# A change to a kernel

A Trainium2 kernel in raw Bass. Each change is traced through the code before it is run; then its result is given, and at the end why.

## The inputs

From the reference program:

~~~python
D_MODEL = 1024
BATCH = 1
SEQ = 512
DEPTH = 1
CHUNK = 64
HEAD_DIM = 64
D_A = 384
HEADS_A = D_A // HEAD_DIM
D_B = 256
HEADS_B = D_B // HEAD_DIM
D_C = 384
HEADS_C = D_C // HEAD_DIM
D_MIX = D_A + D_B + D_C
IN_COLS = 2 * D_A + 3 * D_B + 2 * D_C
CONV_A_WIDTH = 31
CONV_B_WIDTH = 3
SG_BLOCK = 128
PEER_HEADS = 8
D_KEY = 256
N_KEYS = 128
N_EXPERTS = N_KEYS * N_KEYS
TOPK = 16
PEER_BLOCK = 128
PLE_DIM = 256
EPS = 1e-6
D_MIX_2 = D_MODEL
SB_HEADS = 8
SB_HEAD_DIM = 64
SB_WIDTH = SB_HEADS * SB_HEAD_DIM
POOL_WINDOWS = (2, 4, 8, 16)
POOL_GROUPS = len(POOL_WINDOWS)
POOL_WIDTH = D_MIX_2 - SB_WIDTH
POOL_GROUP_DIM = POOL_WIDTH // POOL_GROUPS
IN_PROJ_COLS = 3 * SB_WIDTH + POOL_WIDTH
Q_BLOCK = 128
N_MEM = 256
MEM_HEADS = 4
MEM_HEAD_DIM = D_MODEL // MEM_HEADS
N_EXPERTS_2 = 32
TOP_K = 4
D_FF = D_MODEL
SWIGLU_LIMIT = 7.0
SWIGLU_ALPHA = 1.702
MOE_BLOCK = 128
RMS_EPS = 1e-5
_drawn_inputs = setup_inputs
def setup_inputs(seed=0):
    out = dict(first_inputs(seed))
    for name, value in second_inputs(seed + 1).items():
        if name != "x":
            out[name + "_2"] = value
    return out
def setup_inputs(seed=0):
    import zlib
    import numpy as np
    out = dict(_drawn_inputs(seed))
    spreads = {}
    factors = {'ln_c_b': 2.682,
     'g_mem_q_2': 2.695,
     'b_expert_in_2': 8.0,
     'b_expert_out_2': 8.0,
     'ln_a_b': 2.706,
     'g_ple': 2.695,
     'g_ffn': 3.083}
    for name, (base, spread) in spreads.items():
        noise = np.random.default_rng([zlib.crc32(name.encode()), seed]).standard_normal(out[name].shape)
        drawn = base * np.exp(spread * noise) if base else spread * noise
        out[name] = jnp.asarray(drawn.astype(out[name].dtype))
    for name, factor in factors.items():
        out[name] = (out[name] * factor).astype(out[name].dtype)
    return out
~~~

## The kernel

This version passes the check below. Parts that the changes do not touch are left out, as marked.

~~~python
from contextlib import ExitStack
from itertools import chain
import numpy as np
import concourse.bass as bass
from concourse import mybir
ALU = mybir.AluOpType
ACT = mybir.ActivationFunctionType
F32 = mybir.dt.float32
BF16 = mybir.dt.bfloat16
F16 = mybir.dt.float16
I32 = mybir.dt.int32
U32 = mybir.dt.uint32
AX = mybir.AxisListType.X
P = 128
S = 512
D = 1024
NT = S // P
# ... lines 18 to 25 left out
PH = 8
NK = 128
TOPK = 16
# ... lines 29 to 36 left out
NE = 32
EK = 4
FF = 1024
EPS1, EPS2 = 1e-6, 1e-5
CHUNK = 4096
NOVER = 29
NBO = 32
# ... lines 44 to 46 left out
def capacity(p):
    return 64 + 32 * (p < 16) + 32 * (p < 3) + 32 * (p == NE - 1)
LONG = (3, 4, 5, 0, 6, 7, 8, 1, 9, 10, 11, 2, 12, 13, 14)
ORDER = [NE - 1] + [p for i, p in enumerate(LONG) for p in (p, 16 + i)]
# ... lines 51 to 97 left out
def build(nc, t, out):
    ctx = ExitStack()
    with ctx:
# ... lines 101 to 106 left out
        tok = arena[:, 4 * CHUNK:5 * CHUNK].rearrange("p (t d) -> p t d", t=NT)
# ... lines 108 to 115 left out
        bank = ctx.enter_context(nc.psum_tensor("banks", [P, 8, NC], F32))
        def const(name, lo=0, hi=None):
            o, w = _C[name]
            return cst[:, o + lo:o + (w if hi is None else hi)]
# ... lines 120 to 126 left out
        pe_done = sem("pe_done")
        dve_done = sem("dve_done")
# ... lines 129 to 137 left out
        def steps(eng, labels):
            s = Steps(at[eng], labels)
            at[eng] = s.end()
            return s
# ... lines 142 to 149 left out
        nth = [place[0:i + 1].count(place[i]) for i in range(len(chunks))]
        def chunk_view(i):
            _, k, n = chunks[i]
# ... lines 153 to 156 left out
        def wait_chunk(eng, i):
            eng.wait_ge(chunk_in[place[i]], 16 * nth[i])
        def over(x, n, p=P):
            return x.rearrange("p (g o) -> p g o", o=1).to_broadcast([p, x.shape[1], n])
        class Projection:
# ... lines 162 to 176 left out
            def product(self, eng, i, n):
# ... lines 178 to 184 left out
                mm.then_inc(pe_done, 1)
            def turn(self, eng, i):
                eng.wait_ge(dve_done, self.dv["scale", i])
                for n in range(2):
# ... lines 189 to 191 left out
                    mm.then_inc(pe_done, 1)
            def square(self, eng, i):
# ... lines 194 to 196 left out
                nc.scalar.activation(stat[:, 8 + i:9 + i], stat[:, i:i + 1], ACT.Sqrt, scale=1.0 / D,
                                     bias=const("eps", self.eps_col, self.eps_col + 1)).then_inc(act_done, 1)
            def add(self, eng, i, n):
                eng.wait_ge(pe_done, self.pe["p", i, n])
# ... lines 201 to 209 left out
            def out(self, eng, i):
                for n in range(2):
                    eng.wait_ge(pe_done, self.pe["t", i, n])
                    nc.vector.tensor_copy(self.dstT[:, 4 * n:4 * n + 4, i * P:(i + 1) * P],
                                          bank[:, self.turns[i][n], :].rearrange("p (k m) -> p k m", k=4)).then_inc(dve_done, 1)
        def region(lo, n):
            return X[:, lo:lo + n]
# ... lines 217 to 242 left out
        dvl = []
# ... lines 244 to 248 left out
        dv = steps("dve", dvl)
        with nc.Block() as block:
            @block.sync
            def _(sp):
# ... lines 253 to 260 left out
            def _(eng):
                for i in range(NT):
                    eng.wait_ge(x_in[i], 16)
                    nc.scalar.activation(tok[:, i, :], h[:, i, :], ACT.Square, accum_out=stat[:, i:i + 1]).then_inc(act_done, 1)
# ... lines 265 to 267 left out
                    nc.scalar.activation(stat[:, 4 + i:5 + i], stat[:, i:i + 1], ACT.Sqrt, scale=1.0 / D,
                                         bias=const("eps", 0, 1)).then_inc(act_done, 1)
            @block.vector
            def _(eng):
                gain = param("g_mix")
                for i in range(NT + 1):
                    if i < NT:
# ... lines 275 to 278 left out
                        nc.vector.tensor_scalar(tok[:, i, :], h[:, i, :], rstd, None, ALU.mult).then_inc(dve_done, 1)
                    if i == 1:
                        eng.wait_ge(param_in, 16)
                    if i:
                        for hf in range(2):
                            eng.wait_ge(pe_done, pe["t", i - 1, hf])
                            nc.vector.tensor_tensor(aT[:, 4 * hf:4 * hf + 4, (i - 1) * P:i * P],
                                                    bank[:, 2 * (i - 1) + hf, :].rearrange("p (k m) -> p k m", k=4),
                                                    over(gain[:, 4 * hf:4 * hf + 4], P), ALU.mult).then_inc(dve_done, 1)
            @block.tensor
            def _(eng):
                for i in range(NT):
                    eng.wait_ge(dve_done, dv["scale", i])
                    for hf in range(2):
# ... lines 293 to 295 left out
                        mm.then_inc(pe_done, 1)
# ... lines 297 to 311 left out
        dv = steps("dve", [("pad", c) for c in range(TA)] + [("glu", c) for c in range(TA)]
                   + [x for k in range(WA) for x in V_LN.get(k, []) + [("tap", k, c) for c in range(TA)]]
                   + [("am", 0), ("am", 1), ("ar", 0), ("as", 0), ("u1", 0), ("u2", 0)] + [("u1", 1, i) for i in range(TC)] + [("u2", 1)]
                   + [("ar", 1, 0), ("ar", 1, 1), ("as", 1, 0), ("ar", 1, 2), ("as", 1, 1), ("as", 1, 2)])
# ... lines 316 to 328 left out
        def mixer_sync(sp):
# ... lines 330 to 334 left out
            for c in range(5):
                sp.wait_ge(pe_done, pe["z", max(j for j in range(NJ) if jobs[j][0] == c)])
                load_chunk(sp, C_IN + c + 4)
            projection.sync(sp)
            sp.wait_ge(pe_done, pe["mix", TC - 1])
            sp.wait_ge(dve_done, dv["tap", WA - 1, TA - 1])
            sp.dma_start(keysT[:, :, :], t["sub_keys_T"][:, :, :]).then_inc(late_in, 16)
        def mixer_scalar(eng):
            for j, (_, _, c, tt) in enumerate(jobs):
                eng.wait_ge(pe_done, pe["z", j])
# ... lines 345 to 359 left out
            eng.wait_ge(pe_done, pe["av", 0])
            nc.scalar.activation(zT[:, VAL:VAL + TA, FIRST], bank[:, 3, 0:TA * P].rearrange("p (c m) -> p c m", c=TA), ACT.Sqrt,
                                 bias=const("eps", 0, 1)).then_inc(act_done, 1)
# ... lines 363 to 370 left out
            for c in range(TA):
                eng.wait_ge(pe_done, pe["av", 1, c])
                nc.scalar.activation(zT[:, VAL + c, OTHERS], bank[:, 4 + c, 0:S - P], ACT.Sqrt,
                                     bias=const("eps", 0, 1)).then_inc(act_done, 1)
# ... lines 375 to 377 left out
        def mixer_vector(eng):
            def v_norm(k):
                if k == 19:
# ... lines 381 to 385 left out
                    nc.vector.tensor_tensor(v24, v24, over(m24, HD), ALU.subtract).then_inc(dve_done, 1)
# ... lines 387 to 389 left out
                if k == 25:
# ... lines 391 to 393 left out
                    nc.vector.tensor_tensor(v24, v24, over(r24, HD), ALU.mult).then_inc(dve_done, 1)
# ... lines 395 to 420 left out
            eng.wait_ge(pe_done, pe["am"])
# ... lines 422 to 427 left out
            eng.wait_ge(pe_done, pe["mix", TC - 1])
# ... lines 429 to 453 left out
        def mixer_tensor(eng):
            for j, (c, col, ch, tt) in enumerate(jobs):
# ... lines 456 to 467 left out
                mm.then_inc(pe_done, 1)
            def mix(i):
# ... lines 470 to 475 left out
                mm.then_inc(pe_done, 1)
# ... lines 477 to 480 left out
            mm.then_inc(pe_done, 1)
# ... lines 482 to 488 left out
            mm.then_inc(pe_done, 1)
# ... lines 490 to 492 left out
            for c in range(TA):
                nc.tensor.matmul(bank[:, 4 + c, 0:S - P], const("bones"), zT[:, GATE + c, OTHERS], start=True, stop=True).then_inc(pe_done, 1)
        def mixer_gpsimd(eng):
# ... lines 496 to 505 left out
            for k in range(WB):
                for c in range(TB):
                    w = param("conv_b_w", c * WB + k, c * WB + k + 1)
                    eng.tensor_scalar(dst[k][:, c, :], yb_in[:, c, k:k + S], w, None, ALU.mult).then_inc(pool_done, 1)
# ... lines 510 to 518 left out
        GK = PH * TOPK
        PAIR = 2
        HALF = P // 2
        BLOCK = P // 4
        HT = GK // 2
# ... lines 524 to 548 left out
        hot = region(o + 512, 2 * TOPK * TOPK)
        spare3 = sb("spare3", [P, 3 * D // 2])
        cand = spare3[:, 992:992 + TOPK * TOPK]
        which = spare3[:, 1248:1248 + TOPK]
# ... lines 553 to 586 left out
        for tt in range(NT):
# ... lines 588 to 652 left out
        for i, (pair, _, rest) in enumerate(Q_PAIRS):
# ... lines 654 to 712 left out
        LAST = PASSES - 1
# ... lines 714 to 807 left out
        mx, nmx, rs, ri = ([stat[:, 96 + 8 * i:104 + 8 * i]] + [stat[:, 66 + 4 * i:70 + 4 * i]] * LAST for i in range(4))
        POOL_AT = 1
        pel, acl, dvl, pol = [], [], [], []
# ... lines 811 to 994 left out
        for tt in range(NT):
# ... lines 996 to 1216 left out
        def early_pe(eng, s):
# ... lines 1218 to 1273 left out
            def squares(name, ks):
                for k in ks:
# ... lines 1276 to 1278 left out
                    mm = nc.tensor.matmul(bank[:, b, 0:WS[s]], const("ones"), sqs[s][k], start=k % 4 == 0, stop=k % 4 == 3)
# ... lines 1280 to 1393 left out
        def early_act(eng, s):
# ... lines 1395 to 1418 left out
            def softplus(g):
# ... lines 1420 to 1427 left out
                nc.scalar.activation(x, x, ACT.Ln, bias=const("ones", 0, 1)).then_inc(mid_act, did("act", ("ln", s, g)))
# ... lines 1429 to 1472 left out
            for n, name in enumerate(("psum", "ssum")):
                eng.wait_ge(*when("pe", (name, s)))
                nc.scalar.activation(dev[s][n], bank[:, placed_in[name, s], 0:WS[s]], ACT.Sqrt, scale=1.0 / S,
                                     bias=const("eps", 1, 2)).then_inc(mid_act, did("act", (name[0] + "sd", s)))
# ... lines 1477 to 1617 left out
        def softmax_dve(eng, s):
            for j in range(2 * len(TILES[s])):
# ... lines 1620 to 1622 left out
                nc.vector.tensor_reduce(mx[s][:, 2 * j:2 * j + 2], of_k(bank[:, placed_in[use], :], 2), AX, ALU.max)\
                  .then_inc(mid_dve, did("dve", ("mx", s, j)))
                eng.wait_ge(*when("dve", ("mx", s, j)))
                nc.vector.tensor_scalar(nmx[s][:, 2 * j:2 * j + 2], mx[s][:, 2 * j:2 * j + 2], -SCALE, None, ALU.mult)\
                  .then_inc(mid_dve, did("dve", ("ng", s, j)))
        def shares_dve(eng, s):
# ... lines 1629 to 1633 left out
            for j in range(n):
                pr = prob[s][:, j // 2, j % 2 * 2:j % 2 * 2 + 2, :]
                nc.vector.tensor_tensor(pr, pr, over(ri[s][:, 2 * j:2 * j + 2], NMEM), ALU.mult).then_inc(mid_dve, did("dve", ("p", s, j)))
# ... lines 1637 to 1681 left out
        with nc.Block() as block:
            @block.sync
            def _(sp):
                mixer_sync(sp)
                sp.wait_ge(dve_done, projection.dv["scale", NT - 1])
                sp.dma_start(xn_dram[P:S, :].rearrange("(t p) d -> p t d", p=P), rows[:, 1:NT, :]).then_inc(rows_out, 16)
# ... lines 1688 to 1696 left out
            def _(eng):
                mixer_gpsimd(eng)
                between = Aside(chain(mid_gpsimd(eng, 0), mid_gpsimd(eng, 1)))
                for tt in range(NT):
                    for k in range(GK):
# ... lines 1702 to 1708 left out
                        elif place_of[n] in (0, 1):
                            eng.wait_ge(pe_done, projection.pe["p", 3, 0])
                        elif place_of[n] in (2, 3, 5):
                            eng.wait_ge(pe_done, projection.pe["p", 3, 1])
# ... lines 1713 to 1725 left out
            def _(eng):
                def find(tt, hd):
# ... lines 1728 to 1764 left out
                    nc.vector.tensor_tensor(hot3, over(cf, TOPK), iota16, ALU.is_equal).then_inc(top, 1)
                    yield
                    eng.wait_ge(top, at_["hot"])
# ... lines 1768 to 1774 left out
                    if tt:
                        nth = (tt - 1) * PH + hd
                        if nth:
                            eng.wait_ge(index_spread, 16 * nth)
                        nc.vector.scalar_tensor_tensor(out=which, in0=ef[:, 0:TOPK], scalar=float(NK), in1=ef[:, TOPK:2 * TOPK],
# ... lines 1780 to 1784 left out
                    for q in range(4):
                        g, lo = q // 2, q % 2
                        src = slice(g * HALF, (g + 1) * HALF)
                        nc.vector.scalar_tensor_tensor(out=spread[lo * HALF:(lo + 1) * HALF, :, g], in0=ef[src, lo * 8:lo * 8 + 8],
                                                       scalar=float(NK), in1=ef[src, TOPK + lo * 8:TOPK + lo * 8 + 8],
                                                       op0=ALU.mult, op1=ALU.add).then_inc(top, 1)
                        yield
                def weigh(tt, h0, h1):
# ... lines 1793 to 1800 left out
                    if tt:
                        part = ce[:, h0:h1, :]
                        nc.vector.tensor_tensor(part, part, over(sm[:, PH + h0:PH + h1], TOPK), ALU.mult).then_inc(top, 1)
# ... lines 1804 to 1806 left out
                    for q in range(4):
                        g, lo = q // 2, q % 2
                        src = slice(g * HALF, (g + 1) * HALF)
                        nc.vector.tensor_tensor(spread[lo * HALF:(lo + 1) * HALF, :, :, g], ce[src, h0:h1, lo * 8:lo * 8 + 8],
                                                over(sm[src, PH + h0:PH + h1], 8, HALF), ALU.mult).then_inc(top, 1)
# ... lines 1812 to 1831 left out
                nc.vector.tensor_tensor(ident4, const("iota", 0, BLOCK), const("emod", 0, BLOCK), ALU.is_equal).then_inc(ident2_ok, 1)
# ... lines 1833 to 1841 left out
                for _ in range(length(START[0])):
# ... lines 1843 to 1851 left out
                for _ in opening:
# ... lines 1853 to 1856 left out
                for tt in range(NT):
                    for k in range(GK):
# ... lines 1859 to 1871 left out
                        for _ in range(steps_by(n + 1) - steps_by(n)):
# ... lines 1873 to 1881 left out
            def _(eng):
                def exponentials(item):
                    _, tt, h0, h1 = item
# ... lines 1885 to 1909 left out
                for g in range(2, AHEAD + 1):
# ... lines 1911 to 1914 left out
                    if g == 2:
                        eng.wait_ge(pe_done, projection.pe["p", 3, 1])
# ... lines 1917 to 1932 left out
                def spread_out():
                    heads, nth = 0, 0
# ... lines 1935 to 1989 left out
            def _(eng):
# ... lines 1991 to 2053 left out
                for pair in range(NT * GK // PAIR):
# ... lines 2055 to 2059 left out
                    for half in range(2):
                        for g in range(PAIR):
                            if tt:
                                lo, width = (2 * (k // HT) + g + 2 * half) % 4 * BLOCK, BLOCK
                                first, last = k % HT == 0, k % HT == HT - PAIR
                            else:
                                lo, width = g * HALF, HALF
                                first, last = k == 0, k == GK - PAIR
                            mm = nc.tensor.matmul(bank[lo:lo + width, sum_bank[tt] + half, :], diag[:, (n + g) % NDIAG, 0:width],
                                                  places[place_of[n + g]][:, D + half * NC:D + (half + 1) * NC],
                                                  start=first, stop=last, skip_group_check=True)
# ... lines 2071 to 2077 left out
        lgT = region(o, P)
        o += P
        lg = region(o, NT * NE).rearrange("p (t e) -> p t e", t=NT)
# ... lines 2081 to 2085 left out
        tf = region(o, NT * 8).rearrange("p (t k) -> p t k", t=NT)
        o += NT * 8
        oh, oh2 = (extra[:, lo:lo + NT * EK * NE].rearrange("p (t k e) -> p t k e", t=NT, k=EK) for lo in (384, 896))
        Mf = region(o, NT * NE).rearrange("p (t e) -> p t e", t=NT)
        o += NT * NE
        M = region(o, NT * NE // 2).bitcast(BF16).rearrange("p (t e) -> p t e", t=NT)
        o += NT * NE // 2
        lt16 = region(o, P // 2).bitcast(BF16)
        ones16 = region(o + P // 2, P // 2).bitcast(BF16)
# ... lines 2095 to 2105 stand in the diff
        o += NE * NE
        key, pos, cntf, cape, spare, nb2, bend2, bst2 = (region(o + i * NE, NE) for i in range(8))
        o += 8 * NE
        oge = region(o, NE * MAXO).rearrange("p (e j) -> p e j", e=NE)
        o += NE * MAXO
        NPAIR = NT * EK
        rsel, psel, caps, beyond, rowa, r2, r64, q2, b2sel, base1, base2, gap = (region(o + i * NPAIR, NPAIR) for i in range(12))
# ... lines 2113 to 2118 stand in the diff
        gk = small(0, NPAIR)
        srow = small(16, NPAIR, I32)
        posf = small(32, NE)
        expert_at = small(64, NE, I32)
        slots = small(96, NE, I32)
        blk2f = small(128, NBO + 1)
        blk2 = small(161, NBO + 1, I32)
        slots2 = small(194, NBO + 1, I32, 64)
        hot = sb("hot", [3 * NE, NE], BF16)
# ... lines 2128 to 2142 left out
        parts = [[(0, 64)] + ([(64, capacity(p) - 64)] if capacity(p) > 64 else []) for p in ORDER]
        pieces = [sum(nrows // 32 for x in parts[0:i] for _, nrows in x[1:]) for i in range(NE + 1)]
        seconds = [sum(len(x) - 1 for x in parts[0:i]) for i in range(NE + 1)]
# ... lines 2146 to 2170 left out
        def placed(s, c):
            return SLOTS[(6 * s + c) % 9]
        def loads(s, c):
            return 16 * ((6 * s + c) // 9 + 1)
# ... lines 2175 to 2190 stand in the diff
            with eng.Fori(0, NBO // BATCH) as batch:
                with eng.If(batch * BATCH < n):
                    with eng.Fori(0, BATCH) as i:
                        b = batch * BATCH + i
# ... lines 2195 to 2201 left out
        with nc.Block() as block:
            @block.sync
            def _(sp):
                for s, p in enumerate(ORDER):
                    if s == 0:
                        e6 = 0
                    else:
# ... lines 2209 to 2215 stand in the diff
                        if i == 5:
                            sp.wait_ge(pool_done, po["midc"])
                        if i == 7:
                            sp.wait_ge(rows_in, 16)
                        if i == 8:
                            sp.wait_ge(pe_done, pe["slots2"])
# ... lines 2222 to 2233 left out
                for i in range(3):
                    sp.wait_ge(w_loaded[i], 16 * 22)
                for c in range(6):
                    sp.wait_ge(w_loaded[placed(NE, c)], n * 16 + loads(NE, c) - 16)
# ... lines 2238 to 2245 stand in the diff
                    eng.indirect_dma_start(xg[0:cap, :], None, moe_dram, bass.IndirectOffsetOnAxis(ap=slots[0:cap, p:p + 1], axis=0))\
                       .then_inc(rows_in, 16)
                eng.wait_ge(dve_done, dv["slots2"])
                def body(b):
                    eng.wait_ge(x_t, b * 2 + 2 * NE)
                    eng.sem_inc(pool_turn, 1)
                    eng.tensor_copy(curs[:, :], slots2[:, bass.ds(b, 1)]).then_inc(curs_ready, 1)
# ... lines 2253 to 2258 left out
            def _(eng):
# ... lines 2260 to 2264 left out
                mm.then_inc(pe_done, 1)
                eng.wait_ge(dve_done, dv["lgT"])
                nc.tensor.transpose(bank[:, 1, 0:P], lgT, ident).then_inc(pe_done, 1)
                eng.wait_ge(dve_done, dv["M"])
                for j in range(NT):
                    mm = nc.tensor.matmul(bank[:, 2, 0:NE], ones16, M[:, j, :], start=j == 0, stop=j == NT - 1)
                mm.then_inc(pe_done, 1)
                for tt in range(NT):
                    for j in range(tt + 1):
# ... lines 2274 to 2283 stand in the diff
                        yield slice(n * nrows, (n + 1) * nrows), n * width, width
                def transpose_rows(cap, i):
                    for k in range(4):
                        mm = nc.tensor.transpose(bank[:, XB + i, k * P:k * P + cap], xg[0:cap, (4 * i + k) * P:(4 * i + k + 1) * P],
# ... lines 2288 to 2316 left out
                for i in range(2):
                    transpose_rows(capacity(ORDER[0]), i)
                for s, p in enumerate(ORDER):
                    w = [slot(placed(s, c)) for c in range(6)]
                    one_hot = hot[:, p:p + 1].to_broadcast([3 * NE, 64])
                    nth = [s + 1, seconds[s] + 1]
                    last = len(parts[s]) - 1
                    eng.wait_ge(x_e, 2 * s + 2)
                    for c in range(4):
                        b_, col, done = ((GB, 0, gate_done), (UB, FF, up_done))[c // 2]
                        eng.wait_ge(w_loaded[placed(s, c)], loads(s, c))
                        for i, (r0, nrows) in enumerate(parts[s]):
                            if c == 2 and i == 1:
                                after(eng, y_out[1], seconds[s])
                            mm = into(b_[i], r0, nrows, c, w[c])
                            if i == last:
# ... lines 2333 to 2339 stand in the diff
                                                      start=c2 == 0, stop=c2 == NPAIR - 1)
                            mm.then_inc(pe_done, 1)
                    if s + 1 < NE:
                        eng.wait_ge(rows_in, 16 * (s + 2))
                        transpose_rows(capacity(ORDER[s + 1]), 0)
                    if s == 0:
                        eng.wait_ge(dve_done, dv["slots2"])
                    eng.wait_ge(act_ok[0], 2 * s + 1)
                    transpose_act(0, 0)
                    if s + 1 < NE:
                        transpose_rows(capacity(ORDER[s + 1]), 1)
# ... lines 2351 to 2360 left out
                    else:
                        eng.wait_ge(act_ok[1], pieces[s + 1])
                        for q in range(parts[s][1][1] // 32):
# ... lines 2364 to 2369 left out
                    if last:
                        nrows = parts[s][1][1]
# ... lines 2372 to 2401 left out
            def _(eng):
                eng.wait_ge(dve_done, dv["tsub"])
                nc.scalar.activation(tv[:, :, EK:2 * EK], tv[:, :, EK:2 * EK], ACT.Exp).then_inc(act_done, 1)
                def copy_rows(cap, count):
                    eng.wait_ge(x_t, count)
                    nc.scalar.activation(xT[:, 4:8, 0:cap], bank[:, XB + 1, :].rearrange("p (k m) -> p k m", k=4)[:, :, 0:cap],
                                         ACT.Copy).then_inc(x_e, 1)
                def sigmoid(i, nrows, nth):
                    width = D * nrows // P
                    eng.wait_ge(gate_ok[i], nth)
                    nc.scalar.activation(act_[i][:, 0:width], gsb_[i][:, 0:width], ACT.Sigmoid, scale=1.702).then_inc(sig_ok[i], 1)
                def copy_act(i, q, nth):
                    eng.wait_ge(h_t[i], nth)
                    nc.scalar.activation(piece(hT[i], q), piece(bank[:, HB[q], :], q), ACT.Copy).then_inc(h_e[i], 1)
                def store(i, nrows, nth, row):
                    width = D * nrows // P
                    eng.wait_ge(y_done[i], nth)
                    nc.scalar.activation(ysb[i][:, 0:width], bank[:, YB[i], 0:width], ACT.Copy).then_inc(y_out[i], 1)
                    eng.wait_ge(y_out[i], nth)
# ... lines 2421 to 2424 left out
                copy_rows(capacity(ORDER[0]), 2)
                for s, p in enumerate(ORDER):
                    nth = [s + 1, seconds[s] + 1]
                    for i, (_, nrows) in enumerate(parts[s]):
                        sigmoid(i, nrows, nth[i])
                    for q in range(2):
                        copy_act(0, q, 2 * s + q + 1)
                    if s + 1 < NE:
                        copy_rows(capacity(ORDER[s + 1]), 2 * (s + 2))
                    if len(parts[s]) > 1:
                        for q in range(parts[s][1][1] // 32):
                            copy_act(1, q, pieces[s] + q + 1)
                    for i, (r0, nrows) in enumerate(parts[s]):
                        store(i, nrows, nth[i], p * P + r0)
                def body(b):
                    copy_rows(64, b * 2 + 2 * (NE + 1))
# ... lines 2441 to 2445 left out
                eng.wait_ge(y_st[1], sum(16 * P // x[1][1] for x in parts if len(x) > 1))
# ... lines 2447 to 2449 left out
            def _(eng):
                def V(ins):
                    ins.then_inc(dve_done, 1)
                def copy_rows(cap, count):
                    eng.wait_ge(x_t, count)
                    nc.vector.tensor_copy(xT[:, 0:4, 0:cap], bank[:, XB, :].rearrange("p (k m) -> p k m", k=4)[:, :, 0:cap])\
                      .then_inc(x_e, 1)
                def chosen(x):
                    return x.to_broadcast([P, NT, EK, NE])
                def per_pair(x):
                    return x.rearrange("p t k e -> p (t k) e")
                def line(x, a, n):
# ... lines 2462 to 2467 stand in the diff
                eng.wait_ge(pe_done, pe["lg"])
                V(nc.vector.tensor_tensor(lg, bank[:, 1, 0:NT * NE].rearrange("p (t e) -> p t e", t=NT), over_t(br[:, :]), ALU.add))
                eng.wait_ge(dve_done, dv["lg"])
                for i in range(NT):
                    V(nc.vector.max(tv[:, i, :], lg[:, i, :]))
                for i in range(NT):
                    eng.wait_ge(dve_done, dv["mx", i])
                    V(nc.vector.max_index(ti[:, i, :], tv[:, i, :], lg[:, i, :]))
                eng.wait_ge(dve_done, dv["ix", NT - 1])
                V(nc.vector.tensor_copy(tf, ti))
                V(nc.vector.tensor_tensor(tv[:, :, EK:2 * EK], tv[:, :, 0:EK], tv[:, :, 0:1].to_broadcast([P, NT, EK]), ALU.subtract))
                eng.wait_ge(dve_done, dv["tf"])
                for i in range(NT):
                    V(nc.vector.tensor_tensor(oh[:, i, :, :], over(tf[:, i, 0:EK], NE), over_t(const("iota", 0, NE)), ALU.is_equal))
                eng.wait_ge(dve_done, dv["oh", NT - 1])
# ... lines 2483 to 2489 stand in the diff
                eng.wait_ge(dve_done, dv["key"])
# ... lines 2491 to 2500 stand in the diff
                eng.wait_ge(dve_done, dv["rsel"])
                V(nc.vector.tensor_tensor(oh2, oh, chosen(pos.rearrange("p (t o e) -> p t o e", t=1, o=1)), ALU.mult))
                eng.wait_ge(dve_done, dv["selp"])
                V(nc.vector.tensor_reduce(psel, per_pair(oh2), AX, ALU.add))
                def capacities(out, p_, n):
                    V(nc.vector.tensor_scalar(out, p_, 15.5, None, ALU.is_lt))
                    eng.wait_ge(dve_done, dv["cap1", n])
                    V(nc.vector.scalar_tensor_tensor(out=out, in0=p_, scalar=2.5, in1=out, op0=ALU.is_lt, op1=ALU.add))
                    eng.wait_ge(dve_done, dv["cap2", n])
                    V(nc.vector.scalar_tensor_tensor(out=out, in0=p_, scalar=NE - 1.5, in1=out, op0=ALU.is_gt, op1=ALU.add))
                    eng.wait_ge(dve_done, dv["cap3", n])
                    V(nc.vector.tensor_scalar(out, out, 32.0, 64.0, ALU.mult, ALU.add))
                    eng.wait_ge(dve_done, dv["cap4", n])
                eng.wait_ge(dve_done, dv["psel"])
                capacities(caps, psel, 0)
# ... lines 2516 to 2521 stand in the diff
                eng.wait_ge(dve_done, dv["poseq"])
# ... lines 2523 to 2530 stand in the diff
                V(nc.vector.tensor_reduce(posf[:, :], grid, AX, ALU.add))
                eng.wait_ge(dve_done, dv["eat"])
# ... lines 2533 to 2538 stand in the diff
                V(nc.vector.tensor_scalar(spare, spare, 1.0 / 64, None, ALU.mult))
                eng.wait_ge(dve_done, dv["spare64"])
                V(nc.vector.tensor_tensor(oge, over(spare, MAXO), line(const("iota", 0, MAXO), NE, MAXO), ALU.is_gt))
# ... lines 2542 to 2544 left out
                V(nc.vector.tensor_tensor_scan(out=bend2, data0=const("ones", 0, NE), data1=nb2, initial=0.0, op0=ALU.mult, op1=ALU.add))
                eng.wait_ge(dve_done, dv["bend2"])
                V(nc.vector.tensor_tensor(bst2, bend2, nb2, ALU.subtract))
                V(nc.vector.tensor_copy(live2[:, :], bend2[:, NE - 1:NE]))
                eng.wait_ge(dve_done, dv["bst2"])
# ... lines 2550 to 2556 stand in the diff
                eng.wait_ge(dve_done, dv["r64"])
                V(nc.vector.tensor_tensor(qge, over(r64, MAXO - 1), line(const("iota", 1, MAXO), NPAIR, MAXO - 1), ALU.is_ge))
                eng.wait_ge(dve_done, dv["qge"])
# ... lines 2560 to 2564 left out
                V(nc.vector.tensor_tensor(rowhot2, line(const("iota", 0, 64), NPAIR, 64), over(r2, 64), ALU.is_equal))
                eng.wait_ge(dve_done, dv["blk2s"])
                V(nc.vector.tensor_tensor(blkhot2, line(const("iota", 0, NBO), NPAIR, NBO), over(b2sel, NBO), ALU.is_equal))
                eng.wait_ge(dve_done, dv["blkeq"])
                bh4 = blkhot2.rearrange("p (t k) b -> p t (k b)", t=NT)
                V(nc.vector.tensor_tensor(bh4, bh4, over(const("tok"), EK * NBO), ALU.mult))
                V(nc.vector.scalar_tensor_tensor(out=base1, in0=psel, scalar=float(P), in1=rsel, op0=ALU.mult, op1=ALU.add))
                V(nc.vector.scalar_tensor_tensor(out=base2, in0=b2sel, scalar=64.0, in1=r2, op0=ALU.mult, op1=ALU.add))
                eng.wait_ge(dve_done, dv["base2"])
                V(nc.vector.scalar_tensor_tensor(out=gap, in0=base2, scalar=float(OVER_AT), in1=base1, op0=ALU.add, op1=ALU.subtract))
                eng.wait_ge(dve_done, dv["gap"])
                V(nc.vector.tensor_tensor(gap, gap, beyond, ALU.mult))
                eng.wait_ge(dve_done, dv["gap2"])
                V(nc.vector.tensor_tensor(base1, base1, gap, ALU.add))
                eng.wait_ge(dve_done, dv["frow"])
                V(nc.vector.tensor_copy(srow[:, :], base1))
                V(nc.vector.tensor_tensor(grid, line(bend2, NBO, NE), over(const("iota", 0, NBO), NE), ALU.is_le))
# ... lines 2582 to 2584 left out
                V(nc.vector.tensor_scalar(blk2f[:, 0:NBO], blk2f[:, 0:NBO], float(NE - 1), None, ALU.min))
# ... lines 2586 to 2592 left out
                V(nc.vector.tensor_tensor(gk[:, :].rearrange("p (t k) -> p t k", t=NT), tv[:, :, EK:2 * EK],
                                          over(gsum[:, NT:2 * NT], EK), ALU.mult))
                def clip_gate(i, nrows, nth):
                    width = D * nrows // P
                    eng.wait_ge(gate_done[i], nth)
                    nc.vector.tensor_scalar(gsb_[i][:, 0:width], bank[:, GB[i], 0:width], 7.0, None, ALU.min).then_inc(gate_ok[i], 1)
                def gated(i, nrows, nth):
                    width = D * nrows // P
                    eng.wait_ge(sig_ok[i], nth)
                    nc.vector.tensor_tensor(act_[i][:, 0:width], act_[i][:, 0:width], gsb_[i][:, 0:width], ALU.mult).then_inc(mul_ok[i], 1)
                def activate(i, pieces, nth, before_, stored_before):
                    eng.wait_ge(up_done[i], nth)
                    eng.wait_ge(mul_ok[i], nth)
# ... lines 2606 to 2609 left out
                        eng.wait_ge(up_ok[i], before_ + (q + 1))
                        nc.vector.scalar_tensor_tensor(out=a, in0=u, scalar=1.0, in1=a, op0=ALU.add, op1=ALU.mult).then_inc(act_ok[i], 1)
                stored = [0, 0]
                for s, p in enumerate(ORDER):
# ... lines 2614 to 2624 stand in the diff
                    if s + 1 < NE:
                        copy_rows(capacity(ORDER[s + 1]), 2 * s + 3)
                def body(b):
                    copy_rows(64, b * 2 + (2 * NE + 1))
                    eng.wait_ge(y_done[0], b + NE)
                    nc.vector.tensor_scalar(hot2[:, :], cst[0:3 * NE, _C["emod"][0]:_C["emod"][0] + 64],
                                            blk2f[0:3 * NE, bass.ds(b, 1)], None, ALU.is_equal).then_inc(hot2_ready, 1)
                    clip_gate(0, 64, b + (NE + 1))
                    gated(0, 64, b + (NE + 1))
# ... lines 2634 to 2638 left out
        dv = steps("dve", [x for tt in range(NT) for x in [("add", tt, k) for k in range(EK)]
                           + ([("rstd", tt - 1), ("scale", tt - 1)] if tt else [])] + [("rstd", NT - 1), ("scale", NT - 1)])
        ac = steps("act", [x for tt in range(NT) for x in (("sq", tt), ("sd", tt))])
        at["row"] += 16
        row_at = at["row"]
        with nc.Block() as block:
            @block.gpsimd
            def _(eng):
# ... lines 2647 to 2654 left out
            def _(eng):
                def scale(tt):
# ... lines 2657 to 2660 left out
                    nc.vector.scalar_tensor_tensor(out=tok[:, tt, :], in0=h[:, tt, :], scalar=rstd, in1=grow[:, :],
# ... lines 2662 to 2675 left out
            def _(eng):
                for tt in range(NT):
                    eng.wait_ge(dve_done, dv["add", tt, EK - 1])
                    nc.scalar.activation(tok[:, tt, :], h[:, tt, :], ACT.Square, accum_out=stat[:, tt:tt + 1])\
                      .then_inc(act_done, 1)
                    eng.wait_ge(act_done, ac["sq", tt])
                    nc.scalar.activation(stat[:, 4 + tt:5 + tt], stat[:, tt:tt + 1], ACT.Sqrt, scale=1.0 / D,
                                         bias=const("eps", 1, 2)).then_inc(act_done, 1)
            @block.sync
            def _(sp):
                sp.dma_start(grow[:, :], t["g_final_2"].rearrange("(o d) -> o d", o=1).to_broadcast([P, D]))\
                  .then_inc(row_in, 16)
                for tt in range(NT):
                    sp.wait_ge(dve_done, dv["scale", tt])
                    sp.dma_start(out[0, tt * P:(tt + 1) * P, :], tok[:, tt, :]).then_inc(stored, 16)
# ... lines 2691 to 2697 left out
def kernel(**inputs):
# ... lines 2699 to 2703 left out
    parts = {
# ... lines 2705 to 2713 left out
    arrays["params"] = np.ascontiguousarray(np.concatenate([parts[n] for n in _Q], axis=1))
# ... lines 2715 to 2733 left out
    out = nc.dram_tensor("out_0", (1, S, D), F32, kind="ExternalOutput").ap()
# ... lines 2735 to 2737 left out
~~~

## The check

Each version is built for the chip and then run in the instruction-level simulator with its race detector on. The run must end, and the outputs must be finite and agree with the reference within bounds. A version can fail by a data race, a semaphore race, a deadlock, NaN or inf, wrong values, a read of memory that it has not written, or a refusal by the build. The simulator fills memory that was never written with NaN and refuses most reads of bytes that still belong to an earlier tile.

## Change 1, to the kernel above

~~~diff
--- before.py
+++ after.py
@@ -2095,11 +2095,13 @@
         o += P
         R = region(o, NT * NE).rearrange("p (t e) -> p t e", t=NT)
         o += NT * NE
+        rowhot_at = o
         rowhot = region(o, NT * EK * P // 2).bitcast(F16).rearrange("p (c r) -> p c r", c=NT * EK)
         o += NT * EK * P // 2
         poshot = region(o, NT * EK * NE // 2).bitcast(F16).rearrange("p (c b) -> p c b", c=NT * EK)
         o += NT * EK * NE // 2
         rowhot2 = extra[:, 1408:1408 + NT * EK * 32].bitcast(F16).rearrange("p (c r) -> p c r", c=NT * EK)
+        blkhot2_at = o
         blkhot2 = region(o, NT * EK * NBO // 2).bitcast(F16).rearrange("p (c b) -> p c b", c=NT * EK)
         o += NT * EK * NBO // 2
         grid = region(o, NE * NE).rearrange("p (a b) -> p a b", a=NE)
@@ -2113,6 +2115,10 @@
         o += 12 * NPAIR
         qge = extra[:, 288:288 + NPAIR * (MAXO - 1)].rearrange("p (c j) -> p c j", c=NPAIR)
         gsum = stat[:, 32:32 + 2 * NT]
+        FIRST_ROWS = capacity(NE - 1)
+        firsthot = region(rowhot_at, NT * FIRST_ROWS // 2).bitcast(F16).rearrange("p (t r) -> p t r", t=NT)
+        tok16 = region(blkhot2_at, NT * NE // 2).bitcast(F16).rearrange("p (t e) -> p t e", t=NT)
+        first = gap[:, 0:NT]
         assert o <= CHUNK
         def small(lo, n, dt=F32, rows_=P):
             return extra[0:rows_, lo:lo + n] if dt == F32 else extra[0:rows_, lo:lo + n].bitcast(dt)
@@ -2175,16 +2181,16 @@
         def after(eng, sem_, count):
             if not isinstance(count, int) or count > 0:
                 eng.wait_ge(sem_, count)
-        dvl = ["ones16", "lt16", "lgT", "lg"] + [("mx", i) for i in range(NT)] + [("ix", i) for i in range(NT)] + ["tf", "tsub"]
-        dvl += [("oh", i) for i in range(NT)] + ["Mf", "M", "key", "cntf", "above", "pos"]
-        dvl += ["R", "selr", "rsel", "selp", "psel", ("cap1", 0), ("cap2", 0), ("cap3", 0), ("cap4", 0), "beyond", "rowa", "rowhot", "poseq", "poshot"]
-        dvl += ["eqp", "slots", "eqe", "eat", "eati", "hot"]
+        dvl = ["ones16", "lt16", "tok16", "lgT", "lg"] + [("mx", i) for i in range(NT)] + [("ix", i) for i in range(NT)] + ["tf", "tsub"]
+        dvl += [("oh", i) for i in range(NT)] + ["Mf", "M", "R", "first1", "first2", "firsthot", "key", "cntf", "above", "pos", "slots0"]
+        dvl += ["selr", "rsel", "selp", "psel", ("cap1", 0), ("cap2", 0), ("cap3", 0), ("cap4", 0), "beyond", "rowa", "rowhot", "poseq", "poshot"]
+        dvl += ["eqp", "eqe", "eat", "eati", "hot", "slots"]
         dvl += [("cap1", 1), ("cap2", 1), ("cap3", 1), ("cap4", 1), "spare", "spare64", "oge", "nb2", "bend2", "bst2", "live2", "selb", "b2sel", "r2",
                 "r64", "qge", "q2", "row2", "blk2s", "rowhot2", "blkeq", "blkhot2", "base1", "base2", "gap", "gap2", "frow", "srow",
                 "cmpb", "blk2f", "blk2m", "blk2", "esum", "erec", "gk", "slots2"]
         dv = steps("dve", dvl)
         ac = steps("act", ["exp"])
-        pe = steps("pe", ["lgT", "lg", "cnt", "rank", "slots", "slots2"])
+        pe = steps("pe", ["lgT", "lg", "cnt", "rank", "slots0", "slots", "slots2"])
         ew = t["expert_w"]
         def each_extra(eng, body):
             n = eng.value_load(live2[0:1, 0:1], min_val=0, max_val=NOVER)
@@ -2209,7 +2215,7 @@
                         if s == 1:
                             sp.wait_ge(dve_done, dv["eati"])
                         e6 = sp.value_load(expert_at[0:1, p:p + 1], min_val=0, max_val=NE - 1) * 6
-                    for c in range(6):
+                    for c in ((0, 1, 3, 4, 2, 5) if s == 1 else range(6)):
                         i = 6 * s + c
                         if i < AHEAD_W:
                             continue
@@ -2238,8 +2244,10 @@
                     sp.sem_inc(all_loaded, 1)
             @block.gpsimd
             def _(eng):
-                eng.wait_ge(dve_done, dv["slots"])
+                eng.wait_ge(dve_done, dv["slots0"])
                 for s, p in enumerate(ORDER):
+                    if s == 1:
+                        eng.wait_ge(dve_done, dv["slots"])
                     if s:
                         eng.wait_ge(x_t, 2 * s)
                     cap = capacity(p)
@@ -2274,10 +2282,15 @@
                         mm = nc.tensor.matmul(bank[:, 3, tt * NE:(tt + 1) * NE], lt16 if j == tt else ones16,
                                               M[:, j, :], start=j == 0, stop=j == tt)
                 mm.then_inc(pe_done, 1)
-                eng.wait_ge(dve_done, dv["poshot"])
-                for c in range(NPAIR):
-                    mm = nc.tensor.matmul(bank[:, 4, 0:NE], rowhot[:, c, :], poshot[:, c, :], start=c == 0, stop=c == NPAIR - 1)
+                eng.wait_ge(dve_done, dv["firsthot"])
+                for tt in range(NT):
+                    mm = nc.tensor.matmul(bank[0:FIRST_ROWS, 5, 0:NE], firsthot[:, tt, :], tok16[:, tt, :], start=tt == 0, stop=tt == NT - 1)
                 mm.then_inc(pe_done, 1)
+                def row_lists():
+                    eng.wait_ge(dve_done, dv["poshot"])
+                    for c in range(NPAIR):
+                        mm = nc.tensor.matmul(bank[:, 4, 0:NE], rowhot[:, c, :], poshot[:, c, :], start=c == 0, stop=c == NPAIR - 1)
+                    mm.then_inc(pe_done, 1)
                 def tiles(nrows):
                     width = D * nrows // P
                     for n in range(P // nrows):
@@ -2333,7 +2346,9 @@
                                 mm.then_inc(w_used[c], 1)
                             if c % 2:
                                 bias(b_[i], nrows, col, one_hot).then_inc(done[i], 1)
-                        if s == 0 and c == 1:
+                        if s == 0 and c == 0:
+                            row_lists()
+                        if s == 0 and c == 3:
                             eng.wait_ge(dve_done, dv["blkhot2"])
                             for c2 in range(NPAIR):
                                 mm = nc.tensor.matmul(bank[0:64, 5, 0:NBO], rowhot2[:, c2, :], blkhot2[:, c2, :],
@@ -2462,6 +2477,7 @@
                     return x.rearrange("p (o n) -> p o n", o=1).to_broadcast([P, a, n])
                 V(nc.vector.tensor_copy(ones16, const("ones")))
                 V(nc.vector.tensor_copy(lt16, const("lt")))
+                V(nc.vector.tensor_copy(tok16, over(const("tok"), NE)))
                 eng.wait_ge(pe_done, pe["lgT"])
                 V(nc.vector.tensor_copy(lgT, bank[:, 0, 0:P]))
                 eng.wait_ge(late_in, r_at)
@@ -2483,7 +2499,14 @@
                 V(nc.vector.tensor_reduce(Mf, oh.rearrange("p t k e -> p t e k"), AX, ALU.add))
                 eng.wait_ge(dve_done, dv["Mf"])
                 V(nc.vector.tensor_copy(M, Mf))
-                eng.wait_ge(pe_done, pe["cnt"])
+                eng.wait_ge(pe_done, pe["rank"])
+                V(nc.vector.tensor_copy(R, bank[:, 3, 0:NT * NE].rearrange("p (t e) -> p t e", t=NT)))
+                eng.wait_ge(dve_done, dv["R"])
+                V(nc.vector.scalar_tensor_tensor(out=first, in0=Mf[:, :, 0], scalar=-float(S), in1=R[:, :, 0], op0=ALU.mult, op1=ALU.add))
+                eng.wait_ge(dve_done, dv["first1"])
+                V(nc.vector.tensor_scalar(first, first, float(S), None, ALU.add))
+                eng.wait_ge(dve_done, dv["first2"])
+                V(nc.vector.tensor_tensor(firsthot, line(const("iota", 0, FIRST_ROWS), NT, FIRST_ROWS), over(first, FIRST_ROWS), ALU.is_equal))
                 cnt = bank[:, 2, 0:NE]
                 V(nc.vector.scalar_tensor_tensor(out=key, in0=cnt, scalar=float(NE), in1=const("rev"), op0=ALU.mult, op1=ALU.add))
                 V(nc.vector.tensor_copy(cntf, cnt))
@@ -2491,10 +2514,8 @@
                 V(nc.vector.tensor_tensor(grid, line(key, NE, NE), over(key, NE), ALU.is_gt))
                 eng.wait_ge(dve_done, dv["above"])
                 V(nc.vector.tensor_reduce(pos, grid, AX, ALU.add))
-                eng.wait_ge(dve_done, dv["pos"])
-                eng.wait_ge(pe_done, pe["rank"])
-                V(nc.vector.tensor_copy(R, bank[:, 3, 0:NT * NE].rearrange("p (t e) -> p t e", t=NT)))
-                eng.wait_ge(dve_done, dv["R"])
+                eng.wait_ge(pe_done, pe["slots0"])
+                V(nc.vector.tensor_copy(slots[0:FIRST_ROWS, NE - 1:NE], bank[0:FIRST_ROWS, 5, 0:1]))
                 V(nc.vector.tensor_tensor(oh2, oh, chosen(R.rearrange("p t (o e) -> p t o e", o=1)), ALU.mult))
                 eng.wait_ge(dve_done, dv["selr"])
                 V(nc.vector.tensor_reduce(rsel, per_pair(oh2), AX, ALU.add))
@@ -2516,6 +2537,7 @@
                 V(nc.vector.tensor_tensor(beyond, rsel, caps, ALU.is_ge))
                 eng.wait_ge(dve_done, dv["beyond"])
                 V(nc.vector.scalar_tensor_tensor(out=rowa, in0=beyond, scalar=float(S), in1=rsel, op0=ALU.mult, op1=ALU.add))
+                copy_rows(capacity(ORDER[0]), 1)
                 eng.wait_ge(dve_done, dv["rowa"])
                 V(nc.vector.tensor_tensor(rowhot, line(const("iota"), NPAIR, P), over(rowa, P), ALU.is_equal))
                 V(nc.vector.tensor_tensor(poshot, line(const("iota", 0, NE), NPAIR, NE), over(psel, NE), ALU.is_equal))
@@ -2523,8 +2545,6 @@
                 ph4 = poshot.rearrange("p (t k) b -> p t (k b)", t=NT)
                 V(nc.vector.tensor_tensor(ph4, ph4, over(const("tok"), EK * NE), ALU.mult))
                 V(nc.vector.tensor_tensor(grid, line(pos, NE, NE), over(const("iota", 0, NE), NE), ALU.is_equal))
-                eng.wait_ge(pe_done, pe["slots"])
-                V(nc.vector.tensor_copy(slots[:, :], bank[:, 4, 0:NE]))
                 eng.wait_ge(dve_done, dv["eqp"])
                 V(nc.vector.tensor_tensor(grid, grid, line(const("iota", 0, NE), NE, NE), ALU.mult))
                 eng.wait_ge(dve_done, dv["eqe"])
@@ -2533,6 +2553,8 @@
                 V(nc.vector.tensor_copy(expert_at[:, :], posf[:, :]))
                 V(nc.vector.tensor_scalar(hot[:, :], posf[0:3 * NE, :], cst[0:3 * NE, _C["emod"][0]:_C["emod"][0] + 1], None,
                                           ALU.is_equal))
+                eng.wait_ge(pe_done, pe["slots"])
+                V(nc.vector.tensor_copy(slots[:, 0:NE - 1], bank[:, 4, 0:NE - 1]))
                 capacities(cape, pos, 1)
                 V(nc.vector.tensor_tensor(spare, cntf, cape, ALU.subtract))
                 eng.wait_ge(dve_done, dv["spare"])
@@ -2550,7 +2572,6 @@
                 V(nc.vector.tensor_tensor(oh2, oh, chosen(bst2.rearrange("p (t o e) -> p t o e", t=1, o=1)), ALU.mult))
                 eng.wait_ge(dve_done, dv["selb"])
                 V(nc.vector.tensor_reduce(b2sel, per_pair(oh2), AX, ALU.add))
-                copy_rows(capacity(ORDER[0]), 1)
                 V(nc.vector.tensor_tensor(r2, rsel, caps, ALU.subtract))
                 eng.wait_ge(dve_done, dv["r2"])
                 V(nc.vector.tensor_scalar(r64, r2, 1.0 / 64, None, ALU.mult))
@@ -2614,11 +2635,11 @@
                     nth = [s + 1, seconds[s] + 1]
                     for i, (_, nrows) in enumerate(parts[s]):
                         clip_gate(i, nrows, nth[i])
+                    for i, (_, nrows) in enumerate(parts[s]):
+                        gated(i, nrows, nth[i])
                     if s == 0:
                         eng.wait_ge(pe_done, pe["slots2"])
                         V(nc.vector.tensor_copy(slots2[:, 0:NBO], bank[0:64, HB[0], 0:NBO]))
-                    for i, (_, nrows) in enumerate(parts[s]):
-                        gated(i, nrows, nth[i])
                     for i, (_, nrows) in enumerate(parts[s]):
                         activate(i, nrows // 32, nth[i], 2 * s if i == 0 else pieces[s], stored[i])
                         stored[i] += 16 * P // nrows
~~~

### Trace

1. Hunks in order.
- 2095: names `rowhot_at` and `blkhot2_at`; `o` is unchanged.
- 2113: aliases `firsthot` over `rowhot`, `tok16` over `blkhot2`, `first` over `gap`.
- 2175: reorders the `dvl` labels; adds `slots0` to `dvl` and `pe`.
- 2209: the s=1 weight loads go 0,1,3,4,2,5.
- 2238: the first gather waits for `slots0`, the second for `slots`.
- 2274: adds a small product into bank 5; the bank 4 product moves into `row_lists`.
- 2333: `row_lists` runs after c=0; the `slots2` product moves from c=1 to c=3.
- 2462, 2483, 2491: write `tok16`, R, `first`, `firsthot`, and column NE-1 of `slots`.
- 2516, 2550: `copy_rows(capacity(ORDER[0]), 1)` moves from after `b2sel` to after `rowa`.
- 2523, 2533: the `slots` copy moves after `hot` and covers columns 0..30.
- 2614: `gated` comes before the `slots2` copy.

2. Sizes of the aliases. FIRST_ROWS = capacity(31) = 64+32 = 96. `firsthot` takes 4*96/2 = 192 words of the 4*4*128/2 = 1024 in `rowhot`. `tok16` takes 64 of the 256 in `blkhot2`. `first` takes 4 of the 16 in `gap`. Shapes [128,4,96] and [128,4,32] agree with `line(...)`, `over(first, 96)` and `over(const("tok"), NE)`. Space closes.

3. Does the short list compute expert 0's rows? `first` = R - 512*Mf + 512: R for a token that chose expert 0, R+512 otherwise. Iota 0..95 cannot equal 512 or more. The matmul has lhsT [128,96] and rhs [128,32], so its output is [96,32] in bank 5, 128 bytes per partition, with token numbers at most 511, exact in fp16. An empty row gives 0. At s=0 the loader uses `e6 = 0`, so position 31 is expert 0. The four terms run start at tt=0, stop at tt=3. The values are right.

4. Do the aliases get overwritten too soon? `rowhot` is written after DVE waits for `pe["slots0"]`, so `firsthot` and `tok16` have been read. `blkhot2` comes later still. `gap` is written after `base2`, long after `firsthot` read `first`. `tok16` is written before `firsthot`, and PE waits for the later count. These places close.

5. Label counts. The code after `M` issues R, first1, first2, firsthot, key, cntf, above, pos, slots0, selr. The list is the same. Later come rowa, rowhot, poseq, poshot, eqp, eqe, eat, eati, hot, slots, cap1: again the same, since `copy_rows` increments `x_e`. The removed wait for `pos` is covered before `selp` by the wait for the later `rsel`. The removed `pe["cnt"]` wait is covered by the later `pe["rank"]`.

6. Gather. s=0 reads `slots[0:96, 31:32]` after `slots0`. The later DVE copy writes columns 0:31, which excludes 31, so it does not touch what the first gather reads. s=1 waits for `slots`. Closed.

7. Can the early `copy_rows` deadlock? DVE waits x_t >= 1. The first gather needs only `slots0`, already issued by DVE; PE's transposes follow the gather; DVE then sends x_e and ACT the second x_e (after `tsub`, also earlier). PE passes x_e >= 2, does c=0, and waits for `poshot`, which DVE reaches after `copy_rows`. No printed edge closes a cycle.

8. Weight order at s=1: i = 6,7,9,10,8,11. i=9 and i=10 take the places of i=0 and i=1, used at c=0 and c=1. i=8 waits for `pe["slots2"]`, issued after c=3 of s=0, whose chunks i=2,3 are earlier loads. Each slot still sees its loads in ascending order: `SLOTS[8]` gets 8 then 17. No cycle. i=7 waits for `rows_in` >= 16, which now implies less, but the printed index buffers lie in X and `extra`; what its slot covers is left out.

9. Banks. Bank 5 is `HB[0]`, by the pair `bank[0:64, 5, 0:NBO]` and `bank[0:64, HB[0], 0:NBO]`. The `slots0` read is finished before DVE posts `blkhot2`, so the second product is ordered. PE waits for `dv["slots2"]` before `transpose_act(0, 0)`. Bank 4 is now written between c=0 and c=1, when GB[0] and GB[1] hold open sums, and is read by DVE while PE goes on to UB at c=2. Is bank 4 one of GB or UB? The assignments are left out; no finding.

10. What did the moved `copy_rows` guard? Before, PE's `eng.wait_ge(x_e, 2 * s + 2)` at s=0 needed DVE's copy issued after `b2sel`. DVE is strict FIFO, so that increment came after `eati`, `hot`, `bend2` and the rest. Now it comes after `rowa`. Which PE reads in s=0 leaned on it?
- `rowhot`, `poshot`: own wait in `row_lists`.
- `rowhot2`, `blkhot2`: own wait for `blkhot2`.
- `hot`: `one_hot = hot[:, p:p + 1].to_broadcast([3 * NE, 64])` with p=31, passed to `bias(b_[i], nrows, col, one_hot)` when `c % 2`, so first at c=1.

11. Is c=1 ordered after the write of `hot`? PE's waits by then: `dv["firsthot"]`, the first gather, x_e >= 2 (DVE past `rowa`), `w_loaded`, and `dv["poshot"]`. DVE after `poshot` issues `eqp`, `eqe`, `eat` (a 32x32 reduce), `eati`, then `hot`. So `hot` is five instructions past the count PE has waited for. DVE's next contact with PE, `wait_ge(pe_done, pe["slots"])`, runs the other way. `gate_done` is incremented by the bias itself, so it cannot order it. `wait_ge(dve_done, dv["blkhot2"])` would cover `hot`, but it moved from c=1 to c=3, and at either place it follows the c=1 bias.

12. Could an unprinted wait cover it? The body of `bias` and the lines before the first `transpose_rows` are left out. A wait for `dv["hot"]` ahead of those transposes would make a cycle: DVE sits in `copy_rows` on x_t before it reaches `hot`. Only a wait inside `bias`, or otherwise after the transposes, would save it. The printed old code needed none, since x_e gave the order.

13. Tail. The `slots2` copy after `gated`: gated needs sigmoid, which needs only `gate_ok`; `up_done` is not needed. PE posts `slots2` right after c=3 and then waits for DVE's copy, which DVE can reach. No cycle.

14. Weighing. The arithmetic, aliases, labels and gathers close. The order of the s=0, c=1 bias read of `hot` against DVE's write of it was carried by the late `copy_rows`, and no printed wait replaces it. The read and the write are on two engines with nothing shown between them, so the forecast is a data race on `hot`, with the bank 4 placement a second, unseen risk. The remaining doubt is a wait inside the unprinted `bias`.

Verdict before the run: it fails with a data race (chance of passing: 42 in 100).

### Result

The version failed with a data race.

~~~text
RaceCondition: Single-core race (core 0)
READ(hot) without proper synchronization with prior op WRITE(hot) which is DVE instruction #1889, but this READ is only synchronized with DVE instructions through #1884.
Prior Instruction I-21852 : DVE TensorScalarPtr out=[dt.bfloat16@hot_set:[[32, 96], [1, 32]]] in=[dt.float32@extra_set+32:[[2560, 96], [1, 32]], dt.float32@cst_set+900:[[1254, 96], [1, 1]]] op0=AluOpType.is_equal reverse0=False op1=AluOpType.bypass reverse1=False apply_transpose=False is_tensor_scalar_addr=False is_scalar_tensor_tensor=False is_tensor_tensor_scan=False negate_second_output=False  update:S[dve_done]++1
Current Instruction I-16685 :  PE Matmult out=[dt.float32@banks_set:[[4096, 64], [1, 512]]] in=[dt.bfloat16@spare3_set:[[3072, 96], [1, 512]], dt.bfloat16@hot_set+31:[[32, 96], [0, 64]]] start_tensor_calc=False stop_tensor_calc=True tile_size=(128, 64) tile_position=(0, 0) 
~~~

## Trying a fix

Steps 10 and 11 found it: PE's bias matmult reads `hot` column 31 with DVE known only through #1884 (`poshot`), while #1889 writes `hot`. PE needs a later count; `dv["slots"]` covers `hot` and also the bank 4 read that step 9 left open.

~~~diff
--- before.py
+++ after.py
@@ -2349,4 +2349,5 @@
                         if s == 0 and c == 0:
                             row_lists()
+                            eng.wait_ge(dve_done, dv["slots"])
                         if s == 0 and c == 3:
                             eng.wait_ge(dve_done, dv["blkhot2"])
~~~

The wait stands before the c=1 bias and its count is one past `hot`, so the read follows the write. `row_lists` has already posted `pe["slots"]`, the last thing DVE needs for that copy, so no cycle appears, and no label moves. Bank 4 is also read out before c=2. Left open are a bank 4 that belongs to GB, and the weaker guard of chunk 7, both behind left-out lines; a pass is more likely than not. Chance of passing: 73 in 100.

The patched version passed the check.

The pass confirms that the added wait orders the bias read after the write of `hot`, with no deadlock; the patched version was not run on a chip. It cures the fault with more order than `hot` needs: PE also waits for DVE's `slots` copy, so the c=1 products no longer overlap that copy. A wait for `dv["hot"]` at the same place names the writer itself, but it would not cover DVE's read of bank 4.

## Why change 1 failed

Engines are ordered only by semaphores, and unsynchronised access to the same memory is a real hazard, as the Trainium skill's architecture page states. Before the change, `copy_rows(capacity(ORDER[0]), 1)` stood after `b2sel`, behind the write of `hot`, so PE's `eng.wait_ge(x_e, 2 * s + 2)` carried the order. The change puts that copy after `rowa`, ahead of the write of `hot`, and PE's later wait for `poshot` also stops short of that write. A chip could therefore multiply the bias by a stale selector (not run).

The trace in hindsight. Steps 10 and 11 decided it, and they hold. Step 12 left open a wait inside the unprinted `bias`; the message rules it out. Step 9 left bank 4 unresolved, because the GB and UB assignments are left out. The patched version keeps `row_lists` between c=0 and c=1, and the check finds no fault in that placement; it does not show whether DVE's read of bank 4 could meet a write at c=2, since the added wait orders the two. Step 8's doubt about chunk 7 and `rows_in` brought no failure in the patched version.

To carry over. When a copy or other instruction that signals another engine is moved earlier in its queue, list every read and write that stood ahead of its increment and now follows it. For each one, find the other engine's first conflicting access and a wait, or a chain of waits, that still orders the two.
